# A change to a kernel

A Trainium2 kernel in Tile for eight cores. Each change is traced through the code before it is run; then its result is given, and at the end why.

## The inputs

From the reference program:

~~~python
D_MODEL = 1024
BATCH = 1
SEQ = 2048
DEPTH = 1
CHUNK = 64
CONV_A_GROUPS = 8
CONV_A_GROUP_DIM = D_MODEL // 16
CONV_A_DIM = CONV_A_GROUPS * CONV_A_GROUP_DIM
CONV_A_WIDTH = 3
DN_HEADS = 4
DN_HEAD_DIM = D_MODEL // 8
DN_DIM = DN_HEADS * DN_HEAD_DIM
DN_CONV_WIDTH = 4
MIX_DIM = CONV_A_DIM + DN_DIM
IN_PROJ_DIM = 3 * CONV_A_DIM + 4 * DN_DIM + 2 * DN_HEADS
N_GROUPS = 4
EXPERTS_PER_GROUP = 8
N_EXPERTS = N_GROUPS * EXPERTS_PER_GROUP
TOP_K = 2
EXPERT_FF = D_MODEL // 2
MOE_BLOCK = 128
EPS = 1e-6
kernel_name = "hybrid_conv_deltanet_hmoe_block"
_drawn_inputs = setup_float32
def setup_float32(seed: int = 0) -> dict:
    key = jax.random.key(0)
    ks = jax.random.split(key, 18)
    f32 = jnp.float32
    def normal(k, shape, scale):
        return jax.random.normal(k, shape, f32) * scale
    def gain(k, shape):
        return 1.0 + 0.05 * jax.random.normal(k, shape, f32)
    dt = jnp.exp(jax.random.uniform(ks[7], (DEPTH, DN_HEADS), f32, math.log(1e-3), math.log(1e-1)))
    return {
        "x": normal(ks[0], (BATCH, SEQ, D_MODEL), 1.0),
        "mix_norm_g": gain(ks[1], (DEPTH, D_MODEL)),
        "w_in": normal(ks[2], (DEPTH, D_MODEL, IN_PROJ_DIM), D_MODEL ** -0.5),
        "conv_a_w": normal(ks[3], (DEPTH, CONV_A_WIDTH, CONV_A_DIM), CONV_A_WIDTH ** -0.5),
        "conv_a_norm_g": gain(ks[4], (DEPTH, CONV_A_DIM)),
        "dn_conv_w": normal(ks[5], (DEPTH, DN_CONV_WIDTH, 3 * DN_DIM), DN_CONV_WIDTH ** -0.5),
        "dn_a_log": jnp.log(jax.random.uniform(ks[6], (DEPTH, DN_HEADS), f32, 1.0, 16.0)),
        "dn_dt_bias": dt + jnp.log(-jnp.expm1(-dt)),
        "dn_norm_g": gain(ks[8], (DEPTH, DN_HEAD_DIM)),
        "w_out": normal(ks[9], (DEPTH, MIX_DIM, D_MODEL), MIX_DIM ** -0.5),
        "ffn_norm_g": gain(ks[10], (DEPTH, D_MODEL)),
        "router_group_w": normal(ks[11], (DEPTH, D_MODEL, N_GROUPS), D_MODEL ** -0.5),
        "router_expert_w": normal(ks[12], (DEPTH, D_MODEL, N_EXPERTS), D_MODEL ** -0.5),
        "w_gate": normal(ks[13], (DEPTH, N_EXPERTS, D_MODEL, EXPERT_FF), D_MODEL ** -0.5),
        "w_up": normal(ks[14], (DEPTH, N_EXPERTS, D_MODEL, EXPERT_FF), D_MODEL ** -0.5),
        "w_down": normal(ks[15], (DEPTH, N_EXPERTS, EXPERT_FF, D_MODEL), EXPERT_FF ** -0.5),
        "final_norm_g": gain(ks[16], (D_MODEL,)),
    }
def setup_float32(seed=0):
    import zlib
    import numpy as np
    out = dict(_drawn_inputs(seed))
    spreads = {}
    factors = {}
    for name, (base, spread) in spreads.items():
        noise = np.random.default_rng([zlib.crc32(name.encode()), seed]).standard_normal(out[name].shape)
        drawn = base * np.exp(spread * noise) if base else spread * noise
        out[name] = __import__('jax').numpy.asarray(drawn.astype(out[name].dtype))
    for name, factor in factors.items():
        out[name] = (out[name] * factor).astype(out[name].dtype)
    return out
def setup_inputs():
    return {k: jnp.asarray(v).astype(jnp.bfloat16) for k, v in setup_float32(0).items()}
~~~

## The kernel

This version passes the check below. Parts that the changes do not touch are left out, as marked.

~~~python
import ml_dtypes
import numpy as np
import concourse.bass as bass
from concourse import mybir
from concourse.kernels.custom_comms.mesh import tile_mesh_allgather_device, tile_mesh_einops_device
F32 = mybir.dt.float32
BF = mybir.dt.bfloat16
I32 = mybir.dt.int32
U32 = mybir.dt.uint32
AF = mybir.ActivationFunctionType
OP = mybir.AluOpType
AX = mybir.AxisListType
GROUPS = [list(range(8))]
BIG = 1.0e30
EPS = 1e-6
def input_shard_spec():
    e = ("core_a", "core_b", "hbm")
    return {
        "w_gate": (None, e, None, None),
        "w_up": (None, e, None, None),
        "w_down": (None, e, None, None),
    }
def _consts():
# ... lines 24 to 30 left out
    for l in range(7):
        s = 1 << l
        bi, bj = i[:, None] // s, i[None, :] // s
        m = ((bj == bi + 1) & (bj % 2 == 1)).astype(np.float32)
        lev.append(m + ident)
    blk = (i[:, None] // 64 == i[None, :] // 64).astype(np.float32)
    iota = np.broadcast_to(i.astype(np.float32)[None, :], (128, 128))
    sel = np.concatenate([ident, ucum], axis=1)
    selb = np.concatenate([ident, ustr] + lev + [blk, iota, m_str, m_cau], axis=1).astype(ml_dtypes.bfloat16)
    small = np.zeros((128, 90), np.float32)
    small[:, 0:32] = np.where(np.arange(32) % 8 == 0, 0.0, 1.0)[None, :]
    small[:, 32:40] = (np.arange(8) * 128.0)[None, :]
    small[:, 40:48] = (i + 1.0)[:, None]
    small[:, 48:80] = (np.arange(32) // 8)[None, :]
    small[:, 80] = 1025.0 + i
    return np.ascontiguousarray(sel), np.ascontiguousarray(selb), np.ascontiguousarray(small)
def kernel(tc, ins, outs):
    nc = tc.nc
    out = outs[0]
    V, S, T, G = nc.vector, nc.scalar, nc.tensor, nc.gpsimd
# ... lines 51 to 61 left out
    hall = [nc.dram_tensor(f"hall{w}", [1024, 1024], BF) for w in range(2)]
    part = [nc.dram_tensor(f"part{w}", [1024 + 128, 1024], BF) for w in range(2)]
    pid = nc.sync.partition_id()
    vpid = nc.vector.partition_id()
    def row128(ap):
        return ap.rearrange("(n p) -> n p", p=128)
    with (
        tc.sbuf_pool(name="keep", bufs=1) as keep,
        tc.psum_pool(name="ps", bufs=8) as psp,
    ):
        def ps(shape, dt=F32):
            return psp.tile(shape, dt, name="bank", tag="bank")
        onesb = keep.tile([128, 128], BF, name="onesb")
        V.memset(onesb[:], 1.0)
        identt = keep.tile([128, 128], BF, name="identt")
        G.dma_start(out=identt[:], in_=d_identb[:, :])
        identb = identt[:]
        vecA = keep.tile([56, 128], BF, name="vecA")
# ... lines 80 to 82 left out
        xs = keep.tile([128, 2, 1024], BF, name="xs")
# ... lines 84 to 86 left out
        xh = keep.tile([3, 1024], BF, name="xh")
        nc.sync.dma_start(out=xh[:], in_=x[bass.ds((pid * 256 + 2045) % 2048, 3), :])
        core = keep.tile([128, 2], F32, name="core")
        nc.sync.dma_start(out=core[:], in_=d_core[bass.ds(pid, 1), :].to_broadcast([128, 2]))
        vecB = keep.tile([17, 128], BF, name="vecB")
# ... lines 92 to 94 left out
        eps_t = keep.tile([128, 4], F32, name="eps_t")
# ... lines 96 to 98 left out
        ones32 = keep.tile([128, 128], F32, name="ones32")
        V.memset(ones32[:], 1.0)
        sel = keep.tile([128, sel_np.shape[1]], F32, name="sel")
        ident = sel[:, 0:128]
        ucum = sel[:, 128:256]
        selb = keep.tile([128, selb_np.shape[1]], BF, name="selb")
        ustrb = selb[:, 128:256]
        blkb = selb[:, 1152:1280]
        iotab = selb[:, 1280:1408]
        m_str = selb[:, 1408:1536]
        m_cau = selb[:, 1536:1664]
        small = keep.tile([128, small_np.shape[1]], F32, name="small")
        w_out = keep.tile([128, 8, 1024], BF, name="w_out", tag="wout")
        wr_b = keep.tile([128, 8, 36], BF, name="wr_b")
        gf8 = keep.tile([8, 128], BF, name="gf8")
        gfb = keep.tile([128, 1024], BF, name="gfb")
        gfin = keep.tile([128, 1024], BF, name="gfin")
        x2 = keep.tile([128, 2, 1024], F32, name="x2")
        wmoe = {}
        def load_moe(names, into=None, eng=nc.sync, **kw):
            for j, nm in enumerate(names):
                kind, m = nm[:2], int(nm[2])
                src = {"wg": "w_gate", "wu": "w_up", "wd": "w_down"}[kind]
                kt = 4 if kind == "wd" else 8
                if into is None:
                    wmoe[nm] = keep.tile([128, kt, 4096 // kt], BF, name=nm, **kw)[:]
                else:
                    wmoe[nm] = into[:, j * 4096:j * 4096 + 4096].rearrange("p (k f) -> p k f", k=kt)
                eng.dma_start(out=wmoe[nm], in_=ins[src][0, m].rearrange("(k p) f -> p k f", p=128))
        with tc.sbuf_pool(name="p1", bufs=1) as p1, tc.sbuf_pool(name="wk", bufs=2) as wk, tc.manual_schedule(engines={nc.scalar.engine, nc.tensor.engine}):
            wba = p1.tile([128, 8, 8], BF, name="wba")
            nc.sync.dma_start(out=wba[:], in_=w_in[:, 3584:3592].rearrange("(k p) n -> p k n", p=128))
            adt = p1.tile([128, 2, 4], BF, name="adt")
# ... lines 132 to 135 left out
            zt = p1.tile([128, 1024], BF, name="zt")
            G.memset(zt[:], 0.0)
            wt = {}
            def load_w(g):
                wt[g] = keep.tile([128, 8, 512], BF, name="win", tag="win", bufs=3)
                nc.sync.dma_start(out=wt[g][:], in_=w_in[:, g * 512:(g + 1) * 512].rearrange("(k p) n -> p k n", p=128))
# ... lines 142 to 147 left out
            st = p1.tile([128, 4], F32, name="st")
            V.memset(st[:], 1.0)
            warm2 = ps([128, 512])
            junk = wk.tile([128, 1024], BF, name="junk", tag="rs")
            vT_ps = ps([128, 56], BF)
            T.transpose(vT_ps[:], vecA[:], identb[0:56, 0:56])
            vT = keep.tile([128, 56], F32, name="vT")
# ... lines 155 to 157 left out
            diag = keep.tile([128, 48, 128], BF, name="diag", tag="t16")
            def mk_diag(n, eng):
                for j in range(4):
                    eng.tensor_scalar(diag[:, j * 12 + n, :], identb, vT[:, 8 + j * 12 + n:9 + j * 12 + n], None, OP.mult)
# ... lines 162 to 165 left out
            hn = p1.tile([128, 2, 1024], BF, name="hn", tag="t8")
            hh = wk.tile([128, 1024], BF, name="hh", tag="oo")
            hT = p1.tile([128, 8, 260], BF, name="hT")
# ... lines 169 to 190 left out
            def proj(g, m):
                pp = ps([128, 260])
                for k in range(8):
                    T.matmul(pp[:, 0:259], lhsT=wt[g][:, k, m * 128:(m + 1) * 128], rhs=hT[:, k, 0:259], start=(k == 0), stop=(k == 7))
                return pp
            qkv = p1.tile([128, 12, 256], BF, name="qkv")
            ssp = ps([128, 2, 8])
            pjs = {}
            sqs = {}
            def conv_a(n):
                pp = proj(3 + n // 4, n % 4)
                pjs[n] = wk.tile([128, 260], BF, name="pj", bufs=4)
                S.copy(pjs[n][:, 0:259], pp[:, 0:259])
            def conv_b(n):
                cp = ps([128, 256])
                for j in range(4):
                    T.matmul(cp[:], lhsT=diag[:, j * 12 + n, :], rhs=pjs[n][:, j:j + 256], start=(j == 0), stop=(j == 3))
                th = wk.tile([128, 260], F32, name="th", tag="th")[:, 0:256]
                S.activation(th, cp[:], AF.Tanh, scale=0.5)
                V.scalar_tensor_tensor(qkv[:, n, :], th, 1.0, cp[:], OP.add, OP.mult)
                if n < 8:
                    sqs[n] = wk.tile([128, 256], BF, name="sq", bufs=4)
                    S.activation(sqs[n][:], qkv[:, n, :], AF.Square)
            def conv_c(n):
                for t in range(2):
                    T.matmul(ssp[:, t, n:n + 1], lhsT=sqs[n][:, t * 128:(t + 1) * 128], rhs=onesb[:, 0:1], start=True, stop=True)
            sm = p1.tile([128, 24, 8], F32, name="sm")
            def col(i):
                return sm[:, i, :]
            def col3(i):
                return sm[:, i, :].rearrange("p (t h) -> p t h", t=2)
            hb, gg, Gc, lnk, lnq, R1c, R2c, snb, skb, skd, egl, tmp, tmp2, beta = range(14)
            ba = ps([128, 2, 8])
# ... lines 224 to 226 left out
            ea = p1.tile([128, 4], F32, name="ea")
            V.tensor_tensor(col3(tmp), ba[:, :, 4:8], adt[:, 1:2, :].to_broadcast([128, 2, 4]), OP.add)
            S.activation(ea[:], adt[:, 0, :], AF.Exp)
            V.scalar_tensor_tensor(col(tmp2), col(tmp), -1.0, col(tmp), OP.mult, OP.min)
            S.activation(col(tmp2), col(tmp2), AF.Exp)
            S.activation(col(tmp2), col(tmp2), AF.Ln, bias=eps_t[:, 3:4])
            V.tensor_copy(col3(beta), ba[:, :, 0:4])
            V.scalar_tensor_tensor(col(tmp2), col(tmp), 0.0, col(tmp2), OP.max, OP.add)
            V.scalar_tensor_tensor(col3(gg), col3(tmp2), -1.0, ea[:].unsqueeze(1).to_broadcast([128, 2, 4]), OP.mult, OP.mult)
            seq = [4, 5, 6, 7, 0, 1, 2, 3]
            for i in range(11):
# ... lines 238 to 243 left out
                if i == 3:
                    S.activation(col(beta), col(beta), AF.Tanh, scale=0.5)
                    V.tensor_scalar(col(beta), col(beta), 0.5, 0.5, OP.mult, OP.add)
                    gps = ps([128, 16])
                    T.matmul(gps[:, 0:8], lhsT=ucum, rhs=col(gg), start=True, stop=True)
# ... lines 249 to 253 left out
            for w in range(2):
                nc.sync.dma_start(out=part[w][0:1024, :].rearrange("(t p) d -> p t d", p=128), in_=zt[:].unsqueeze(1).to_broadcast([128, 8, 1024]))
            G.dma_start(out=small[:], in_=d_small[:, :])
            G.dma_start(out=wr_b[:, :, 0:4], in_=ins["router_group_w"][0].rearrange("(k p) n -> p k n", p=128))
            G.dma_start(out=wr_b[:, :, 4:36], in_=ins["router_expert_w"][0].rearrange("(k p) n -> p k n", p=128))
# ... lines 259 to 263 left out
            S.activation(col3(lnk), ssp[:, :, 4:8], AF.Ln, bias=eps_t[:, 1:2])
            V.scalar_tensor_tensor(col(R1c), col(lnk), 0.5, col(Gc), OP.mult, OP.add)
            V.scalar_tensor_tensor(col(R2c), col(lnq), -0.5, col(Gc), OP.mult, OP.add)
            V.tensor_scalar(col(R2c), col(R2c), float(np.log(128.0 ** -0.5)), None, OP.add)
            V.scalar_tensor_tensor(col(tmp2), col(lnk), -0.5, col(Gc), OP.mult, OP.add)
            V.tensor_scalar(col(hb), col(beta), 0.5, None, OP.mult)
            pxa = keep.tile([128, 4096], BF, name="pxa", tag="pxa")
            pxb = keep.tile([128, 4096], BF, name="pxb", tag="pxb")
            def sub(tl, lo, n):
                return tl[:, lo:lo + 8 * n].rearrange("p (u f) -> p u f", u=8)
            vbk = sub(pxa, 0, 256)
            kd = p1.tile([128, 8, 128], BF, name="kd")
            def bc(c, t):
                return sm[:, c, t * 4:t * 4 + 4].unsqueeze(2).to_broadcast([128, 4, 128])
            Ln_ = sub(pxa, 2048, 128)
            AT = p1.tile([128, 8, 128], BF, name="AT")
            qd = p1.tile([128, 8, 128], BF, name="qd")
            ee = p1.tile([128, 2, 4, 128], F32, name="ee", tag="t4")
            r1s, r2s, kks, qks = [], [], [], []
            for t in range(2):
                r1 = ps([128, 4, 128])
                for h in range(4):
                    u = t * 4 + h
                    T.matmul(r1[:, h, :], lhsT=identb, rhs=m_str, start=True, stop=False)
                    T.matmul(r1[:, h, :], lhsT=sm[:, R1c, u:u + 1].to_broadcast([128, 128]), rhs=ident, start=False, stop=True)
                r1s.append(r1)
            S.activation(col(tmp), col(lnk), AF.Exp, scale=-0.5)
            V.scalar_tensor_tensor(col(snb), col(tmp), -1.0, col(beta), OP.mult, OP.mult)
# ... lines 292 to 304 left out
            def prep_k():
                S.activation(col(tmp2), col(tmp2), AF.Exp)
                V.tensor_tensor(col(skb), col(tmp2), col(beta), OP.mult)
                V.tensor_tensor(col(tmp), col(skd), col(R1c), OP.subtract)
                S.activation(col(egl), col(skd), AF.Exp)
                S.activation(col(skd), col(tmp), AF.Exp)
            def prep_kt(t):
                us = slice(t * 4, t * 4 + 4)
                kps = ps([128, 4, 128], BF)
                for h in range(4):
                    T.transpose(kps[:, h, :], qkv[:, 4 + h, t * 128:(t + 1) * 128], identb)
                V.tensor_tensor(vbk[:, us, 128:256], kps[:], bc(skb, t), OP.mult)
                V.tensor_tensor(kd[:, us, :], kps[:], bc(skd, t), OP.mult)
            def prep_v(t):
                us = slice(t * 4, t * 4 + 4)
                kps = ps([128, 4, 128], BF)
                for h in range(4):
                    T.transpose(kps[:, h, :], qkv[:, 8 + h, t * 128:(t + 1) * 128], identb)
                V.tensor_tensor(vbk[:, us, 0:128], kps[:], bc(hb, t), OP.mult)
            def prep_r(t):
# ... lines 325 to 330 left out
                e2, e3 = ee[:, t], wk.tile([128, 4, 128], F32, name="e3", tag="oo")[:]
# ... lines 332 to 337 left out
            def prep_q(t):
                us = slice(t * 4, t * 4 + 4)
                tsl = slice(t * 128, (t + 1) * 128)
                qk = ps([128, 4, 128])
                for h in range(4):
                    T.matmul(qk[:, h, :], lhsT=qkv[:, 4 + h, tsl], rhs=qkv[:, h, tsl], start=True, stop=True)
                V.tensor_tensor(AT[:, us, :], qk[:], ee[:, t], OP.mult)
            z2 = p1.tile([128, 4, 256], BF, name="z2")
            def z_tile(m):
                pp = proj(6, m)
                th = wk.tile([128, 260], F32, name="th", tag="th")[:, 0:256]
                S.activation(th, pp[:, 3:259], AF.Tanh, scale=0.5)
                V.scalar_tensor_tensor(z2[:, m, :], th, 1.0, pp[:, 3:259], OP.add, OP.mult)
            fill = [prep_k, lambda: conv_b(8), lambda: (conv_a(11), conv_b(9)), lambda: conv_b(10), lambda: conv_b(11),
                    lambda: prep_kt(0), lambda: prep_kt(1), lambda: prep_v(0), lambda: prep_v(1),
                    lambda: z_tile(0), lambda: z_tile(1), lambda: z_tile(2), lambda: z_tile(3)]
            def filler():
                if fill:
                    fill.pop(0)()
            DT = sub(pxa, 3072, 128)
            D = sub(pxb, 0, 128)
            G.tensor_copy(DT, identb.unsqueeze(1).to_broadcast([128, 8, 128]))
            G.tensor_copy(D, identb.unsqueeze(1).to_broadcast([128, 8, 128]))
            def halves(ap, s, odd):
                return ap.rearrange("p u (b o s) -> p u b o s", o=2, s=s)[:, :, :, 1 if odd else 0, :]
            for l in range(7):
                s = 1 << l
                Q = sub(pxb, 1024 + l % 3 * 1024, 128)
# ... lines 366 to 377 left out
                for t in range(2):
                    us = slice(t * 4, t * 4 + 4)
                    p2 = ps([128, 4, 64 // s, s])
                    for h in range(4):
                        u = t * 4 + h
                        T.matmul(p2[:, h], lhsT=D[:, u, :], rhs=halves(Q[:, u:u + 1, :], s, True)[:, 0], start=True, stop=True)
                    if l < 6:
                        p3 = ps([128, 4, 64 // s, s])
                        for h in range(4):
                            u = t * 4 + h
                            T.matmul(p3[:, h], lhsT=Q[:, u, :], rhs=halves(D[:, u:u + 1, :], s, False)[:, 0], start=True, stop=True)
                    S.copy(halves(DT[:, us, :], s, True), p2[:])
                    if l < 6:
                        V.tensor_copy(halves(D[:, us, :], s, False), p3[:])
# ... lines 392 to 398 left out
            uw = p1.tile([128, 8, 256], BF, name="uw", tag="t4b")
# ... lines 400 to 405 left out
            M0 = p1.tile([128, 4, 128], BF, name="M0")
            N0 = p1.tile([128, 4, 128], BF, name="N0")
            M1T = p1.tile([128, 4, 128], BF, name="M1T")
            for h in range(4):
                pn = ps([128, 256])
                T.matmul(pn[:], lhsT=kd[:, h, :], rhs=uw[:, h, :], start=True, stop=True)
                S.copy(N0[:, h, :], pn[:, 0:128])
                V.scalar_tensor_tensor(M0[:, h, :], ident, sm[:, egl, h:h + 1], pn[:, 128:256], OP.mult, OP.subtract)
                pm = ps([128, 128])
                T.matmul(pm[:], lhsT=uw[:, 4 + h, 128:256], rhs=kd[:, 4 + h, :], start=True, stop=True)
                V.scalar_tensor_tensor(M1T[:, h, :], ident, sm[:, egl, 4 + h:5 + h], pm[:], OP.mult, OP.subtract)
            mn = p1.tile([128, 4, 256], BF, name="mn")
            for h in range(4):
                pm = ps([128, 256])
                T.matmul(pm[:, 0:128], lhsT=M0[:, h, :], rhs=M1T[:, h, :], start=True, stop=True)
                T.matmul(pm[:, 128:256], lhsT=M1T[:, h, :], rhs=N0[:, h, :], start=True, stop=False)
                T.matmul(pm[:, 128:256], lhsT=kd[:, 4 + h, :], rhs=uw[:, 4 + h, 0:128], start=False, stop=True)
                S.copy(mn[:, h, :], pm[:])
            mnall = keep.tile([128, 8, 1024], BF, name="mnall", tag="t16")
            tile_mesh_allgather_device(tc, mnall[:], mn[:].rearrange("p h f -> p (h f)"), "R p f -> S p R f", replica_groups=GROUPS)
            load_moe(["wd1"], tag="pxa")
            load_moe(["wg2"], tag="pxb")
            vB_ps = ps([128, 17], BF)
            T.transpose(vB_ps[:], vecB[:], identb[0:17, 0:17])
            vB = keep.tile([128, 17], F32, name="vB")
            V.tensor_copy(vB[:], vB_ps[:])
            chs, yas = [], []
            def a_hc(m):
                ph = proj(0, m)
                pcx = proj(2, m)
                ac = wk.tile([128, 260], F32, name="ac", tag="th")
                S.copy(ac[:, 0:259], pcx[:, 0:259])
                ch = wk.tile([128, 260], F32, name="ch", tag="th")
                V.tensor_tensor(ch[:, 0:259], ph[:, 0:259], ac[:, 0:259], OP.mult)
                yc = p1.tile([128, 256], F32, name=f"yc{m}")
                V.tensor_scalar(yc[:], ch[:, 1:257], vB[:, m:m + 1], None, OP.mult)
                V.scalar_tensor_tensor(yc[:], ch[:, 2:258], vB[:, 4 + m:5 + m], yc[:], OP.mult, OP.add)
                V.scalar_tensor_tensor(yc[:], ch[:, 3:259], vB[:, 8 + m:9 + m], yc[:], OP.mult, OP.add)
                chs.append(yc)
            def a_b(m):
                pbb = proj(1, m)
                V.tensor_tensor(chs[m][:], chs[m][:], pbb[:, 3:259], OP.mult)
            def a_norm(m):
                sq = wk.tile([128, 512], BF, name="sqn")
                S.activation(sq[:, 0:256], chs[m][:], AF.Square)
                pv = ps([128, 256])
                T.matmul(pv[:], lhsT=blkb, rhs=sq[:, 0:256], start=True, stop=True)
                rs = wk.tile([128, 512], F32, name="rs", tag="rs")
                S.activation(rs[:, 0:256], pv[:], AF.Ln, scale=1.0 / 64, bias=eps_t[:, 0:1])
                S.activation(rs[:, 0:256], rs[:, 0:256], AF.Exp, scale=-0.5)
                V.scalar_tensor_tensor(yT[:, m, :], chs[m][:], vB[:, 12 + m:13 + m], rs[:, 0:256], OP.mult, OP.mult)
            yT = p1.tile([128, 8, 256], BF, name="yT")
            tc.keep_in_program_order(S.preload_act_table_set("natural_log_exp_and_others"))
            prep_r(0)
            a_hc(0)
            prep_r(1)
            a_hc(1)
            prep_q(0)
            prep_q(1)
            a_hc(2)
            a_hc(3)
            BT = p1.tile([128, 4, 256], BF, name="BT")
            for h in range(4):
                pb = ps([128, 256])
                T.matmul(pb[:, 0:128], lhsT=uw[:, h, 128:256], rhs=AT[:, h, :], start=True, stop=True)
                T.matmul(pb[:, 128:256], lhsT=uw[:, 4 + h, 128:256], rhs=AT[:, 4 + h, :], start=True, stop=True)
                V.tensor_tensor(BT[:, h, 0:128], qd[:, h, :], pb[:, 0:128], OP.subtract)
                b1 = wk.tile([128, 128], BF, name="b1")
                V.tensor_tensor(b1[:], qd[:, 4 + h, :], pb[:, 128:256], OP.subtract)
                pc = ps([128, 256])
                T.matmul(pc[:, 0:128], lhsT=M0[:, h, :], rhs=b1[:], start=True, stop=True)
                T.matmul(pc[:, 128:256], lhsT=uw[:, h, 0:128], rhs=AT[:, h, :], start=True, stop=True)
                S.copy(BT[:, h, 128:256], pc[:, 0:128])
                if h == 0:
                    oloc = p1.tile([128, 4, 256], F32, name="oloc", tag="t4")
                V.tensor_copy(oloc[:, h, 0:128], pc[:, 128:256])
                pd = ps([128, 128])
                T.matmul(pd[:], lhsT=uw[:, 4 + h, 0:128], rhs=AT[:, 4 + h, :], start=True, stop=False)
                T.matmul(pd[:], lhsT=N0[:, h, :], rhs=b1[:], start=False, stop=True)
                V.tensor_copy(oloc[:, h, 128:256], pd[:])
            def rstd_bc(dst, src2d, n, lhs):
                sq = wk.tile([128, 512], BF, name="sqn")
                S.activation(sq[:], src2d, AF.Square)
                pv = ps([128, 512])
                T.matmul(pv[:], lhsT=lhs, rhs=sq[:], start=True, stop=True)
                S.activation(dst, pv[:], AF.Ln, scale=1.0 / n, bias=eps_t[:, 0:1])
                S.activation(dst, dst, AF.Exp, scale=-0.5)
            Sall = p1.tile([128, 8, 512], BF, name="Sall", tag="t8")
            V.memset(Sall[:, 0, :], 0.0)
            mnv = mnall[:].rearrange("p r (h f) -> p r h f", h=4)
            fill = [lambda: a_b(0), lambda: a_b(1), lambda: (a_b(2), a_norm(0)), lambda: (a_b(3), a_norm(1)), lambda: a_norm(2), lambda: a_norm(3)]
            V.tensor_copy(Sall[:, 1, :].rearrange("p (h f) -> p h f", h=4), mnv[:, 0, :, 128:256])
            for r in range(1, 7):
                psd = ps([128, 2, 128])
                psa = ps([128, 2, 128])
                for h in range(2, 4):
                    T.matmul(psa[:, h - 2, :], lhsT=identb, rhs=mnv[:, r, h, 128:256], start=True, stop=False)
                    T.matmul(psa[:, h - 2, :], lhsT=mnv[:, r, h, 0:128], rhs=Sall[:, r, h * 128:(h + 1) * 128], start=False, stop=True)
                for h in range(2):
                    T.matmul(psd[:, h, :], lhsT=mnv[:, r, h, 0:128], rhs=Sall[:, r, h * 128:(h + 1) * 128], start=True, stop=True)
                S.copy(Sall[:, r + 1, 256:512].rearrange("p (h f) -> p h f", h=2), psa[:])
                V.tensor_tensor(Sall[:, r + 1, 0:256].rearrange("p (h f) -> p h f", h=2), psd[:], mnv[:, r, 0:2, 128:256], OP.add)
                if fill:
                    fill.pop(0)()
            Sin = p1.tile([128, 4, 128], BF, name="Sin")
            V.tensor_copy(Sin[:].rearrange("p h f -> p (h f)"), Sall[:, bass.ds(vpid, 1), :].rearrange("p a f -> p (a f)"))
            while fill:
                fill.pop(0)()
            late = keep.tile([128, 8192], BF, name="late", tag="t16")
            load_moe(["wu2", "wd2"], into=late)
            load_moe(["wg3", "wu3", "wd3"], tag="win", bufs=3)
            hg = p1.tile([128, 1], F32, name="hg")
            V.tensor_scalar(hg[:], vB[:, 16:17], 0.5, None, OP.mult)
            for h2 in range(2):
                po = ps([128, 2, 256])
                for i in range(2):
                    h = h2 * 2 + i
                    T.matmul(po[:, i, :], lhsT=Sin[:, h, :], rhs=BT[:, h, :], start=True, stop=True)
                oo = wk.tile([128, 512], F32, name="oo", tag="oo")
                V.tensor_tensor(oo[:].rearrange("p (i f) -> p i f", i=2), po[:], oloc[:, h2 * 2:h2 * 2 + 2, :], OP.add)
                rs = wk.tile([128, 512], F32, name="rs", tag="rs")
                rstd_bc(rs[:], oo[:], 128.0, onesb[:])
                V.scalar_tensor_tensor(oo[:], oo[:], hg[:, 0:1], rs[:], OP.mult, OP.mult)
                V.tensor_tensor(yT[:, 4 + h2 * 2:6 + h2 * 2, :], oo[:].rearrange("p (i f) -> p i f", i=2), z2[:, h2 * 2:h2 * 2 + 2, :], OP.mult)
            for t in range(2):
                for nh in range(2):
                    po = ps([128, 512])
                    for k in range(8):
                        T.matmul(po[:], lhsT=yT[:, k, t * 128:(t + 1) * 128], rhs=w_out[:, k, nh * 512:(nh + 1) * 512], start=(k == 0), stop=(k == 7))
                    V.tensor_tensor(x2[:, t, nh * 512:(nh + 1) * 512], po[:], xs[:, t, nh * 512:(nh + 1) * 512], OP.add)
        with tc.sbuf_pool(name="p2", bufs=1) as p2, tc.sbuf_pool(name="w2", bufs=2) as w2, tc.manual_schedule(engines={nc.scalar.engine, nc.tensor.engine, nc.gpsimd.engine}):
            st2 = p2.tile([128, 2], F32, name="st2")
            h2 = p2.tile([128, 2, 1024], BF, name="h2")
            gps2 = ps([128, 128], BF)
            T.transpose(gps2[:, 0:8], gf8[:], identb[0:8, 0:8])
            gfT = p2.tile([128, 8], F32, name="gfT")
            V.tensor_copy(gfT[:], gps2[:, 0:8])
            wr = p2.tile([128, 8, 36], F32, name="wr")
            V.tensor_tensor(wr[:], wr_b[:], gfT[:].unsqueeze(2).to_broadcast([128, 8, 36]), OP.mult)
            lg = p2.tile([128, 2, 40], F32, name="lg")
            V.memset(lg[:], -BIG)
            metaA = [p2.tile([128, 8, 4], F32, name=f"metaA{w}") for w in range(2)]
            def route(t):
                junk2 = w2.tile([128, 1024], BF, name="junk2", tag="fin")
                S.activation(junk2[:], x2[:, t, :], AF.Square, accum_out=st2[:, t:t + 1])
                S.activation(st2[:, t:t + 1], st2[:, t:t + 1], AF.Ln, scale=1.0 / 1024, bias=eps_t[:, 0:1])
                S.activation(st2[:, t:t + 1], st2[:, t:t + 1], AF.Exp, scale=-0.5)
                xT = w2.tile([128, 8, 128], F32, name="xT", tag="ob")
                for kh in range(2):
                    tp = ps([128, 4, 128])
                    for k in range(4):
                        T.transpose(tp[:, k, :], x2[:, t, (kh * 4 + k) * 128:(kh * 4 + k + 1) * 128], ident)
                    if kh == 0:
                        V.tensor_copy(xT[:, kh * 4:kh * 4 + 4, :], tp[:])
                    else:
                        S.copy(xT[:, kh * 4:kh * 4 + 4, :], tp[:])
                pl = ps([128, 36])
                for k in range(8):
                    T.matmul(pl[:], lhsT=xT[:, k, :], rhs=wr[:, k, :], start=(k == 0), stop=(k == 7))
                V.tensor_scalar(lg[:, t, 0:4], pl[:, 0:4], st2[:, t:t + 1], None, OP.mult)
                V.tensor_scalar(lg[:, t, 8:40], pl[:, 4:36], st2[:, t:t + 1], None, OP.mult)
                meta = w2.tile([128, 4], F32, name="meta")
                m8 = w2.tile([128, 8], F32, name="m8")
                i8 = w2.tile([128, 8], U32, name="i8")
                sc = w2.tile([128, 8], F32, name="sc")
                V.max(m8[:], lg[:, t, 0:8])
                V.max_index(i8[:], m8[:], lg[:, t, 0:8])
                V.tensor_copy(sc[:, 0:1], i8[:, 0:1])
                V.tensor_scalar(sc[:, 1:2], m8[:, 0:1], -1.0, None, OP.mult)
                eg = w2.tile([128, 4], F32, name="eg")
                S.activation(eg[:], lg[:, t, 0:4], AF.Exp, bias=sc[:, 1:2], accum_out=sc[:, 2:3])
                ml = w2.tile([128, 32], F32, name="ml")
                V.tensor_scalar(ml[:], small[:, 48:80], sc[:, 0:1], -BIG, OP.not_equal, OP.mult)
                V.tensor_tensor(ml[:], ml[:], lg[:, t, 8:40], OP.add)
                v8 = w2.tile([128, 8], F32, name="v8")
                j8 = w2.tile([128, 8], U32, name="j8")
                V.max(v8[:], ml[:])
                V.max_index(j8[:], v8[:], ml[:])
                V.tensor_tensor(sc[:, 4:5], v8[:, 1:2], v8[:, 0:1], OP.subtract)
                S.activation(sc[:, 5:6], sc[:, 4:5], AF.Exp)
                V.tensor_copy(meta[:, 0:2], j8[:, 0:2])
                V.tensor_scalar(sc[:, 6:7], sc[:, 5:6], 1.0, sc[:, 2:3], OP.add, OP.mult)
                V.reciprocal(meta[:, 2:3], sc[:, 6:7])
                V.tensor_tensor(meta[:, 3:4], meta[:, 2:3], sc[:, 5:6], OP.mult)
                tile_mesh_einops_device(tc, metaA[t][:], meta[:], repeat="R p f -> S p R f", replica_groups=GROUPS, stream="meta")
            def send(t, after=None):
                i = V.scalar_tensor_tensor(h2[:, t, :], x2[:, t, :], st2[:, t:t + 1], gfb[:], OP.mult, OP.mult)
                if after is not None:
                    tc.add_manual_dep(i.ins, after.ins.name, mybir.DependencyInfo(mybir.DependencyClass.Sync, mybir.DependencyReason.DATA), reason="row gathers first")
                tile_mesh_einops_device(tc, hall[t][:, :].rearrange("(r p) d -> p r d", r=8), h2[:, t, :], repeat="R p d -> S p R d", replica_groups=GROUPS, stream="h")
            def slots(w):
                mv = metaA[w][:].rearrange("p r f -> p f r")
                le = w2.tile([128, 2, 8], F32, name="le")
                V.tensor_scalar(le[:], mv[:, 0:2, :], core[:, 1:2], None, OP.subtract)
                eq = w2.tile([128, 2, 4, 8], F32, name="eq")
                for m in range(4):
                    V.tensor_scalar(eq[:, :, m, :], le[:], float(m), None, OP.is_equal)
                eqf = eq[:].rearrange("p c m r -> p c (m r)")
                msk = w2.tile([128, 32], BF, name="msk")
                V.tensor_tensor(msk[:], eqf[:, 0, :], eqf[:, 1, :], OP.add)
                pr = ps([128, 64])
                T.matmul(pr[:, 0:32], lhsT=ustrb, rhs=msk[:], start=True, stop=True)
                T.matmul(pr[:, 32:64], lhsT=onesb[:], rhs=msk[:], start=True, stop=True)
                tot = w2.tile([128, 2, 32], F32, name="tot")
                V.tensor_copy(tot[:].rearrange("p a f -> p (a f)"), pr[:])
                inc = w2.tile([128, 32], F32, name="inc")
                V.tensor_tensor_scan(inc[:], small[:, 0:32], tot[:, 1, :], 0.0, OP.mult, OP.add)
                rk = w2.tile([128, 32], F32, name="rk")
                V.tensor_tensor(rk[:], inc[:], tot[:, 1, :], OP.subtract)
                V.tensor_tensor(rk[:], rk[:], tot[:, 0, :], OP.add)
                rsel = w2.tile([128, 2, 32], F32, name="rsel")
                V.tensor_tensor(rsel[:], eqf, rk[:].unsqueeze(1).to_broadcast([128, 2, 32]), OP.mult)
                rc = w2.tile([128, 2, 8], F32, name="rc")
                V.tensor_reduce(rc[:], rsel[:].rearrange("p c (m r) -> p c r m", m=4), AX.X, OP.add)
                ob = w2.tile([128, 16, 128], BF, name="ob", tag="ob")
                for i in range(16):
                    V.tensor_scalar(ob[:, i, :], iotab, rc[:, i // 8, i % 8:i % 8 + 1], None, OP.is_equal)
                ghi = w2.tile([128, 2, 8], BF, name="ghi")
                V.tensor_copy(ghi[:], mv[:, 2:4, :])
                glo = w2.tile([128, 2, 8], F32, name="glo")
                V.tensor_tensor(glo[:], mv[:, 2:4, :], ghi[:], OP.subtract)
                rv = w2.tile([128, 16, 4, 4], BF, name="rv")
                for c in range(2):
                    for f, src in enumerate((small[:, 32:40], small[:, 40:48], ghi[:, c, :], glo[:, c, :])):
                        V.tensor_tensor(rv[:, c * 8:c * 8 + 8, f, :], eq[:, c, :, :].rearrange("p m r -> p r m"), src.unsqueeze(2).to_broadcast([128, 8, 4]), OP.mult)
                pi = ps([128, 4, 4])
                for i in range(16):
                    T.matmul(pi[:].rearrange("p f a -> p (f a)"), lhsT=ob[:, i, :], rhs=rv[:, i, :, :].rearrange("p f a -> p (f a)"), start=(i == 0), stop=(i == 15))
                sl = w2.tile([128, 4, 4], F32, name="sl")
                V.tensor_copy(sl[:], pi[:])
                id1 = w2.tile([128, 4], F32, name="id1")
                V.scalar_tensor_tensor(id1[:], sl[:, 0, :], -1.0, sl[:, 1, :], OP.add, OP.add)
                gidx = w2.tile([128, 4], I32, name="gidx")
                V.tensor_scalar(gidx[:], id1[:], 0.0, None, OP.max)
                emp = w2.tile([128, 4], F32, name="emp")
                V.tensor_scalar(emp[:], id1[:], 0.0, small[:, 80:81], OP.is_lt, OP.mult)
                sidx = w2.tile([128, 4], I32, name="sidx")
                V.tensor_tensor(sidx[:], id1[:], emp[:], OP.add)
                gat = w2.tile([128, 4], F32, name="gat")
                V.tensor_tensor(gat[:], sl[:, 2, :], sl[:, 3, :], OP.add)
                V.tensor_scalar(gat[:], gat[:], 0.5, None, OP.mult)
                return gidx, sidx, gat
            last = [None]
            def gather(w, m, gidx):
                X = w2.tile([128, 1024], BF, name="X", bufs=6)
                last[0] = G.indirect_dma_start(out=X[:], out_offset=None, in_=hall[w][:, :], in_offset=bass.IndirectOffsetOnAxis(ap=gidx[:, m:m + 1].bitcast(U32), axis=0))
                return X
            def gate_up(w, m, X):
                XT = w2.tile([128, 8, 128], BF, name="XT")
                tp = ps([128, 8, 128], BF)
                for k in range(8):
                    T.transpose(tp[:, k, :], X[:, k * 128:(k + 1) * 128], identb)
                V.tensor_copy(XT[:, 0:4, :], tp[:, 0:4, :])
                S.copy(XT[:, 4:8, :], tp[:, 4:8, :])
                pg = ps([128, 4, 128])
                pu = ps([128, 4, 128])
                for wn, pp in ((f"wg{m}", pg), (f"wu{m}", pu)):
                    for f in range(4):
                        for k in range(8):
                            T.matmul(pp[:, f, :], lhsT=wmoe[wn][:, k, f * 128:(f + 1) * 128], rhs=XT[:, k, :], start=(k == 0), stop=(k == 7))
                th = w2.tile([128, 4, 128], F32, name="th2")
                S.activation(th[:], pg[:], AF.Tanh, scale=0.5)
                V.scalar_tensor_tensor(th[:], th[:], 1.0, pg[:], OP.add, OP.mult)
                act = w2.tile([128, 4, 128], BF, name="act", bufs=3)
                V.tensor_tensor(act[:], th[:], pu[:], OP.mult)
                return act
            def down(w, m, act, sidx, gat):
                y = w2.tile([128, 1024], BF, name="y", bufs=3)
                for nh in range(2):
                    py = ps([128, 512])
                    for f in range(4):
                        T.matmul(py[:], lhsT=act[:, f, :], rhs=wmoe[f"wd{m}"][:, f, nh * 512:(nh + 1) * 512], start=(f == 0), stop=(f == 3))
                    if nh == 0:
                        S.activation(y[:, 0:512], py[:], AF.Copy, scale=gat[:, m:m + 1])
                    else:
                        V.tensor_scalar(y[:, 512:1024], py[:], gat[:, m:m + 1], None, OP.mult)
                G.indirect_dma_start(out=part[w][:, :], out_offset=bass.IndirectOffsetOnAxis(ap=sidx[:, m:m + 1].bitcast(U32), axis=0), in_=y[:], in_offset=None, compute_op=OP.add)
            rcvs = {}
            def combine(w):
                rcvs[w] = keep.tile([128, 2, 8, 512], BF, name="rcv", tag="wout")
                for nh in range(2):
                    tile_mesh_einops_device(tc, rcvs[w][:, nh], part[w][0:1024, nh * 512:(nh + 1) * 512], rearrange="R (S p) d -> S p R d", sizes={"p": 128}, replica_groups=GROUPS, stream=f"a2a{nh}")
            st3 = p2.tile([128, 4], F32, name="st3")
            def final(t):
                rcv = rcvs[t]
                for nh in range(2):
                    pf = ps([128, 512])
                    for r in range(8):
                        T.matmul(pf[:], lhsT=identb, rhs=rcv[:, nh, r, :], start=(r == 0), stop=(r == 7))
                    V.tensor_tensor(x2[:, t, nh * 512:(nh + 1) * 512], x2[:, t, nh * 512:(nh + 1) * 512], pf[:], OP.add)
                    junk3 = w2.tile([128, 1024], BF, name="junk2", tag="fin")
                    S.activation(junk3[:, 0:512], x2[:, t, nh * 512:(nh + 1) * 512], AF.Square, accum_out=st3[:, nh:nh + 1])
                V.tensor_tensor(st3[:, 2:3], st3[:, 0:1], st3[:, 1:2], OP.add)
                tc.keep_in_program_order(S.preload_act_table_set("natural_log_exp_and_others"))
                S.activation(st3[:, 2:3], st3[:, 2:3], AF.Ln, scale=1.0 / 1024, bias=eps_t[:, 0:1])
                S.activation(st3[:, 2:3], st3[:, 2:3], AF.Exp, scale=-0.5)
                fin = w2.tile([128, 1024], BF, name="fin", tag="fin")
                finA = p2.tile([128, 2, 8, 512], BF, name="finA", tag="finA")
                for nh in range(2):
                    V.scalar_tensor_tensor(fin[:, nh * 512:(nh + 1) * 512], x2[:, t, nh * 512:(nh + 1) * 512], st3[:, 2:3], gfin[:, nh * 512:(nh + 1) * 512], OP.mult, OP.mult)
                    tile_mesh_einops_device(tc, finA[:, nh], fin[:, nh * 512:(nh + 1) * 512], repeat="R p d -> S p R d", replica_groups=GROUPS, stream=f"f{nh}")
                    nc.sync.dma_start(out=out[0].rearrange("(r t p) d -> t p r d", r=8, t=2)[t, :, :, nh * 512:(nh + 1) * 512], in_=finA[:, nh])
            route(0)
            send(0)
            route(1)
            tab = [slots(0)]
            Xs = {(0, m): gather(0, m, tab[0][0]) for m in range(4)}
            send(1, last[0])
            tab.append(slots(1))
            acts = {}
            acts[0, 0] = gate_up(0, 0, Xs[0, 0])
            acts[0, 1] = gate_up(0, 1, Xs[0, 1])
            for j in range(4):
                Xs[1, j] = gather(1, j, tab[1][0])
            seq = [(w, m) for w in range(2) for m in range(4)]
            for i in range(8):
                w, m = seq[i]
                if i > 0 and i + 1 < 8:
                    acts[seq[i + 1]] = gate_up(*seq[i + 1], Xs[seq[i + 1]])
                if i == 5:
                    final(0)
                down(w, m, acts[w, m], tab[w][1], tab[w][2])
                if m == 3:
                    combine(w)
            final(1)
~~~

## The check

Each version is built for the chip and then run in the instruction-level simulator with its race detector on. The run must end, and the outputs must be finite and agree with the reference within bounds. A version can fail by a data race, a semaphore race, a deadlock, NaN or inf, wrong values, a read of memory that it has not written, or a refusal by the build. The simulator fills memory that was never written with NaN and refuses most reads of bytes that still belong to an earlier tile. Tile gives a tile its slot at its first write; tiles of one tag take their slots in the order in which the code first writes them, while other ready work may be reordered; a deadlock over slots is found when the kernel is built.

## Change 1, to the kernel above

~~~diff
--- before.py
+++ after.py
@@ -593,6 +593,7 @@
                 if after is not None:
                     tc.add_manual_dep(i.ins, after.ins.name, mybir.DependencyInfo(mybir.DependencyClass.Sync, mybir.DependencyReason.DATA), reason="row gathers first")
                 tile_mesh_einops_device(tc, hall[t][:, :].rearrange("(r p) d -> p r d", r=8), h2[:, t, :], repeat="R p d -> S p R d", replica_groups=GROUPS, stream="h")
+            npass = p2.tile([1, 2], I32, name="npass")
             def slots(w):
                 mv = metaA[w][:].rearrange("p r f -> p f r")
                 le = w2.tile([128, 2, 8], F32, name="le")
@@ -617,9 +618,6 @@
                 V.tensor_tensor(rsel[:], eqf, rk[:].unsqueeze(1).to_broadcast([128, 2, 32]), OP.mult)
                 rc = w2.tile([128, 2, 8], F32, name="rc")
                 V.tensor_reduce(rc[:], rsel[:].rearrange("p c (m r) -> p c r m", m=4), AX.X, OP.add)
-                ob = w2.tile([128, 16, 128], BF, name="ob", tag="ob")
-                for i in range(16):
-                    V.tensor_scalar(ob[:, i, :], iotab, rc[:, i // 8, i % 8:i % 8 + 1], None, OP.is_equal)
                 ghi = w2.tile([128, 2, 8], BF, name="ghi")
                 V.tensor_copy(ghi[:], mv[:, 2:4, :])
                 glo = w2.tile([128, 2, 8], F32, name="glo")
@@ -628,26 +626,38 @@
                 for c in range(2):
                     for f, src in enumerate((small[:, 32:40], small[:, 40:48], ghi[:, c, :], glo[:, c, :])):
                         V.tensor_tensor(rv[:, c * 8:c * 8 + 8, f, :], eq[:, c, :, :].rearrange("p m r -> p r m"), src.unsqueeze(2).to_broadcast([128, 8, 4]), OP.mult)
+                cmx = w2.tile([128, 1], F32, name="cmx")
+                V.tensor_reduce(cmx[:], inc[:].rearrange("p (m r) -> p m r", r=8)[:, :, 7], AX.X, OP.max)
+                over = w2.tile([128, 7], F32, name="over")
+                V.tensor_scalar(over[:], small[:, 33:40], cmx[:, 0:1], None, OP.is_lt)
+                ovs = w2.tile([128, 1], F32, name="ovs")
+                V.tensor_reduce(ovs[:], over[:], AX.X, OP.add)
+                V.tensor_copy(npass[:, w:w + 1], ovs[0:1, :])
+                return rc, rv
+            def table(rc, rv, sfx=""):
+                ob = w2.tile([128, 16, 128], BF, name="ob", tag="ob")
+                for i in range(16):
+                    V.tensor_scalar(ob[:, i, :], iotab, rc[:, i // 8, i % 8:i % 8 + 1], None, OP.is_equal)
                 pi = ps([128, 4, 4])
                 for i in range(16):
                     T.matmul(pi[:].rearrange("p f a -> p (f a)"), lhsT=ob[:, i, :], rhs=rv[:, i, :, :].rearrange("p f a -> p (f a)"), start=(i == 0), stop=(i == 15))
-                sl = w2.tile([128, 4, 4], F32, name="sl")
+                sl = w2.tile([128, 4, 4], F32, name="sl" + sfx)
                 V.tensor_copy(sl[:], pi[:])
-                id1 = w2.tile([128, 4], F32, name="id1")
+                id1 = w2.tile([128, 4], F32, name="id1" + sfx)
                 V.scalar_tensor_tensor(id1[:], sl[:, 0, :], -1.0, sl[:, 1, :], OP.add, OP.add)
-                gidx = w2.tile([128, 4], I32, name="gidx")
+                gidx = w2.tile([128, 4], I32, name="gidx" + sfx)
                 V.tensor_scalar(gidx[:], id1[:], 0.0, None, OP.max)
-                emp = w2.tile([128, 4], F32, name="emp")
+                emp = w2.tile([128, 4], F32, name="emp" + sfx)
                 V.tensor_scalar(emp[:], id1[:], 0.0, small[:, 80:81], OP.is_lt, OP.mult)
-                sidx = w2.tile([128, 4], I32, name="sidx")
+                sidx = w2.tile([128, 4], I32, name="sidx" + sfx)
                 V.tensor_tensor(sidx[:], id1[:], emp[:], OP.add)
-                gat = w2.tile([128, 4], F32, name="gat")
+                gat = w2.tile([128, 4], F32, name="gat" + sfx)
                 V.tensor_tensor(gat[:], sl[:, 2, :], sl[:, 3, :], OP.add)
                 V.tensor_scalar(gat[:], gat[:], 0.5, None, OP.mult)
                 return gidx, sidx, gat
             last = [None]
-            def gather(w, m, gidx):
-                X = w2.tile([128, 1024], BF, name="X", bufs=6)
+            def gather(w, m, gidx, **kw):
+                X = w2.tile([128, 1024], BF, name="X", **(kw or dict(bufs=6)))
                 last[0] = G.indirect_dma_start(out=X[:], out_offset=None, in_=hall[w][:, :], in_offset=bass.IndirectOffsetOnAxis(ap=gidx[:, m:m + 1].bitcast(U32), axis=0))
                 return X
             def gate_up(w, m, X):
@@ -708,10 +718,20 @@
             route(0)
             send(0)
             route(1)
-            tab = [slots(0)]
+            rcv0 = slots(0)
+            tab = [table(*rcv0)]
             Xs = {(0, m): gather(0, m, tab[0][0]) for m in range(4)}
             send(1, last[0])
-            tab.append(slots(1))
+            rcv1 = slots(1)
+            tab.append(table(*rcv1))
+            nps = [nc.values_load(npass[0:1, w:w + 1], min_val=0, max_val=7) for w in range(2)]
+            with tc.If(nps[0] + nps[1] > 0):
+                for w, (rc, rv) in enumerate((rcv0, rcv1)):
+                    with tc.For_i(0, nps[w], 1):
+                        V.tensor_scalar(rc[:], rc[:], -128.0, None, OP.add)
+                        gi, si, ga = table(rc, rv, "x")
+                        for m in range(4):
+                            down(w, m, gate_up(w, m, gather(w, m, gi, tag="Xx", bufs=1)), si, ga)
             acts = {}
             acts[0, 0] = gate_up(0, 0, Xs[0, 0])
             acts[0, 1] = gate_up(0, 1, Xs[0, 1])
~~~

### Trace

**Step 1. The diff by hunk.**
- Hunk 1 adds `npass`, a [1, 2] int32 tile in `p2`.
- Hunk 2 takes the one-hot `ob` (tag "ob", shared with `xT`) out of `slots`.
- Hunk 3 adds `cmx`, `over` and `ovs`, writes `npass[:, w:w+1]`, and makes `slots` return `rc, rv`. The table arithmetic becomes `table(rc, rv, sfx)`, with separate names for the "x" suffix. `gather` takes a tag and bufs.
- Hunk 4 calls the two parts, loads two pass counts into registers, and puts a `tc.If` holding two `tc.For_i` loops before `acts`. The loop bodies touch, among others, `rc`, the "x" tiles, `Xx`, the banks, `act`, `y` and `part[w]`.

**Step 2. Is the pass count right?** `small[:, 0:32]` is 0 where the index is a multiple of 8, so the scan `inc` restarts for each expert m. Column r = 7 therefore holds that expert's total over eight cores. The totals come from a matmul with `onesb`, so every partition holds them. The view [:, :, 7] is [128, 4], and its X maximum is [128, 1].

`small[:, 33:40]` holds 128, 256, ..., 896. `is_lt` counts thresholds below the maximum: 128 gives 0, 129 gives 1, 256 gives 1, and 1024 gives 7. These are the extra passes needed, and they fit `max_val=7`. All operands are SBUF fp32, and `cmx` is a legal [128, 1] scalar. The values 0 to 7 convert exactly to int32.

**Step 3. Who writes `npass` before it is read?** `slots(0)` writes column 0 and `slots(1)` writes column 1, both from partition 0 of `ovs`. Both calls precede `nc.values_load(npass[0:1, w:w + 1], ...)`. Tile tracks the read after write and emits the waits, so no unwritten byte is read.

**Step 4. Does the split table still compute the same thing?** `table(*rcv0)` runs the same 16 compares, the same 16 matmuls from start to stop, and the same index arithmetic. `rc` and `rv` have two buffers and `slots` is called twice, so both pairs stay live through the If without a third claim on their slots. The names `gidx`, `sidx` and `gat` also have two buffers and two calls. The suffix "x" keeps loop tables out of those slots. If they shared a tag, the live `tab` would block them; the suffix closes that.

**Step 5. What would one extra pass do?** `V.tensor_scalar(rc[:], rc[:], -128.0, ...)` turns rank 128 into 0 and rank 255 into 127. First trip: ranks 128 to 255 match `iotab`. A fourth trip covers 512 to 639; the seventh covers 896 to 1023. Unmatched tokens have zero in `rv` through `eq`, so whichever row they match adds nothing.

An empty slot gives `id1 = -1`, hence gather row 0 and scatter row -1 + 1025 + i = 1024 + i. That lies inside the 1152 rows of `part`, and its gate is 0. A superfluous trip would thus be harmless. The earlier ordinary table read `rc` before the subtraction, and Tile tracks that write after read.

**Step 6. Is a pass taken at all here?** The kernel before the change covers only ranks 0 to 127 in each half and agrees with the reference. The mean is 1024 * 2 / 32 = 64 per expert and half. Zero passes is by far the likeliest count, so the If is expected to be skipped. The later code must then stand alone. `acts`, the ordinary gathers for w = 1 and all eight `down` calls remain after the If and use no tile first written inside it. `last[0]` is overwritten in the loop, but `send(1, last[0])` has already used it.

**Step 7. Can the new tiles deadlock over slots?** Four gathers hold four of the six `X` slots across the If. The loop gather uses `tag="Xx", bufs=1`, so it claims none of them. Its single slot is released after the transposes of `gate_up`, before the next m needs it. `ob` has two slots: `xT` twice, the two ordinary tables, then the loop tables, each releasing after its matmuls. `act` and `y` have three slots and no live holder at the If. `gate_up` needs three banks and `down` one at a time, of eight. No cycle appears.

**Step 8. Do the cores block one another at the If?** Every engine that branches needs the count, hence `metaA[1]` from all cores. Those sends are issued in `route(1)`, before the If on every core, as is `send(1)`. No communication sits inside the If, so cores may branch differently without missing a partner. No wait before the If depends on work after it.

**Step 9. Are accumulations into `part[w]` ordered?** The Trainium skill's DMA page warns that an accumulate beside another access of the same bytes loses writes unless the earlier semaphore is awaited. Queue order would not be enough. Here the loop calls the same `down`, and Tile emits semaphores for the overlapping `part[w]` accesses. The loop back edge is a drain and a full barrier. The zero fill through `zt` is also tracked.

**Step 10. Does it fit?** The total may be near the limit, so bytes per partition, with 32-byte padding, are added.
- Printed `keep` tiles come to 99,648, including 24,576 for "win" and 16,384 each for "wout" and "t16".
- Five expert tiles (`wg0`, `wu0`, `wd0`, `wg1`, `wu1`) have their loads left out; as own tiles they add 40,960, making 140,608.
- `p2` before the change: 22,304, of which `finA` is 16,384.
- `w2` before the change: 12,640 * 2 = 25,280, plus X 12,288, act 3,072 and y 6,144, making 46,784.
- Before: 209,696.
- New: `npass` 32; `cmx`, `over`, `ovs` 192; `slx` 128; five small "x" tiles 320; `Xx` 2,048. Sum 2,720.
- After: 212,416.

The Trainium skill's SBUF page gives about 208 KiB usable, which is 212,992. A few hundred bytes remain, provided the omitted lines hold no further persistent tile. The sum closes narrowly, and the single `Xx` slot is what makes it close.

**Step 11. Control flow within the manual schedule.** A Tile If is one scheduling unit, and the scalar, tensor and gpsimd orders now place the If before `gate_up(0, 0)`. This delays work without reversing any dependency. Loads across engines, and semaphores on a skipped branch, are Tile's to balance; no printed line defeats that.

**Step 12. Weighing.** No certain fault was found. The riskiest new access is the loop's accumulate into `part[w]`, closed by Tile's tracking and, here, by an If most likely skipped. The remaining doubts are the narrow space and control flow around communication streams. The forecast is a pass.

Verdict before the run: it passes the check (chance of passing: 69 in 100).

### Result

The version passed the check.

## Why change 1 passed

A near version deadlocked:

~~~text
concourse.bass_interp.DeadlockException: Deadlock detected!
Tile X_2096 (needed by I-2025, BassTileConditionalBlock from kernel.py::730) is waiting for a slot of tag 'X' (without tag= or offset=, a tile's tag is its name) of pool 'w2' (bufs=6); only 3 of that tag's slots are held (by X_1805, X_1809, X_1813), but this control-flow block can't start until as many are free as its body uses.
If the tiles on a line above must be live at the same time, raise bufs= for their tag or give some of them another tag.
Core 0, ins I-2982, InstMatmult from kernel.py::667 deadlocked waiting for instruction I-2025, BassTileConditionalBlock from kernel.py::730 to start in instruction I-2982
[cut]
~~~

From that version to this one:

~~~diff
--- before.py
+++ after.py
@@ -657,6 +657,6 @@
                 return gidx, sidx, gat
             last = [None]
-            def gather(w, m, gidx):
-                X = w2.tile([128, 1024], BF, name="X", bufs=6)
+            def gather(w, m, gidx, **kw):
+                X = w2.tile([128, 1024], BF, name="X", **(kw or dict(bufs=6)))
                 last[0] = G.indirect_dma_start(out=X[:], out_offset=None, in_=hall[w][:, :], in_offset=bass.IndirectOffsetOnAxis(ap=gidx[:, m:m + 1].bitcast(U32), axis=0))
                 return X
@@ -725,6 +725,4 @@
             rcv1 = slots(1)
             tab.append(table(*rcv1))
-            acts = {}
-            acts[0, 0] = gate_up(0, 0, Xs[0, 0])
             nps = [nc.values_load(npass[0:1, w:w + 1], min_val=0, max_val=7) for w in range(2)]
             with tc.If(nps[0] + nps[1] > 0):
@@ -734,5 +732,7 @@
                         gi, si, ga = table(rc, rv, "x")
                         for m in range(4):
-                            down(w, m, gate_up(w, m, gather(w, m, gi)), si, ga)
+                            down(w, m, gate_up(w, m, gather(w, m, gi, tag="Xx", bufs=1)), si, ga)
+            acts = {}
+            acts[0, 0] = gate_up(0, 0, Xs[0, 0])
             acts[0, 1] = gate_up(0, 1, Xs[0, 1])
             for j in range(4):
~~~

The riskiest place is the row tile gathered inside the `tc.If`. Four gathers, `Xs[0, 0]` to `Xs[0, 3]`, are issued before it and read by `gate_up` only after it. If the loop drew on the same six-slot tag, the block would compete with tiles that only later code releases.

The near version did that. Its `gate_up(0, 0, ...)` before the If freed one tile, leaving three held, as the message lists. The deciding rule is the message's: a block "can't start until as many are free as its body uses". Three free slots did not suffice; the exact need is not printed, though the body holds eight gathers. The holders are likely `Xs[0, 1]` to `Xs[0, 3]`; their later transposes sit behind the block, as the waiting `InstMatmult` indicates.

Here `gather(w, m, gi, tag="Xx", bufs=1)`, enabled by `**(kw or dict(bufs=6))`, gives the body a tag with no holder outside. Its one slot is free at entry, so the four `X` tiles may stay held. Moving `acts[0, 0] = gate_up(0, 0, Xs[0, 0])` below the If also leaves no `act` slot held across it. That the old order would have blocked on `act` as well is likely, not run.

In the kernel before the change, no block stood between gathers and readers.

On a chip. No chip run of this version is shown, and a pass in the simulator leaves that open.

The trace in hindsight. The forecast was right. Step 7 decided it: four of six `X` slots held, `Xx` separate, and no live holder of `act` or `y`. It did not state that a block can't start until as many slots are free as its body uses, but for `X`, `act` and `y` its findings satisfy that rule. Recounted, step 10 holds: 99,648 + 40,960 + 22,304 + 46,784 = 209,696, plus 2,720 is 212,416, leaving a few hundred bytes of about 208 KiB. Its five expert tiles rest on left-out lines. Step 6's zero trip count is an inference, and the run does not show whether the loop body executed. The result settles the build's space and the slot doubts; correctness of a taken pass on overflowing ranks, steps 5 and 9, remains not run as far as printed.

To carry over. When a Tile conditional block is inserted between gathers and their readers, list for every tag first written in its body the slots still held at entry whose release comes only after the block. Where these held slots leave fewer free than the body uses, give the body its own tag or raise `bufs=`.
